# A change to a kernel

A Trainium2 kernel in raw Bass. Each change is traced through the code before it is run; then its result is given, and at the end why.

## The inputs

From the reference program:

~~~python
D_MODEL = 1024
BATCH = 1
SEQ = 512
DEPTH = 2
GRID_W = 64
CTX_LEN = 256
HEAD_DIM = 64
NA_HEADS = 6
NA_DIM = NA_HEADS * HEAD_DIM
NA_ROWS = 8
NA_COLS = 16
NA_QBLOCK = 16
NA_KSPAN = 32
HG_HEADS = 6
HG_DK = 64
HG_DV = 64
HG_DIM = HG_HEADS * HG_DV
HG_CHUNK = 64
CONV_DIM = 256
CONV_WIDTH = 3
MIX_DIM = NA_DIM + HG_DIM + CONV_DIM
N_EXPERTS = 16
EXPERT_DIM = 512
EC_CAPACITY_FACTOR = 2
ROPE_BASE = 10000.0
NORM_EPS = 1e-6
N_MOD = 6
N_A_LAYERS = DEPTH // 2
N_B_LAYERS = DEPTH - N_A_LAYERS
A_HEADS = D_MODEL // (2 * HEAD_DIM)
A_VDIM = 2 * HEAD_DIM
A_QK_WIDTH = A_HEADS * 2 * HEAD_DIM
A_V_WIDTH = A_HEADS * A_VDIM
B_HEADS = D_MODEL // HEAD_DIM
B_WIDTH = B_HEADS * HEAD_DIM
FFN_HIDDEN = 256 * ((8 * D_MODEL // 3 + 255) // 256)
BLOCK_Q = 128
NUM_BUCKETS = 32
MAX_DISTANCE = 128
N_MOD_2 = 9
EPS = 1e-6
_drawn_inputs = setup_inputs
def setup_inputs(seed=0):
    out = dict(first_inputs(seed))
    for name, value in second_inputs(seed + 1).items():
        if name != "x":
            out[name + "_2"] = value
    return out
def setup_inputs(seed=0):
    import zlib
    import numpy as np
    out = dict(_drawn_inputs(seed))
    spreads = {}
    factors = {'na_q_norm': 8.0,
     'na_k_norm': 8.0,
     'na_rpb': 6.395,
     'hg_norm': 3.269,
     'norm_g_2': 7.381,
     'a_lambda_2': 37.638,
     'a_subln_g_2': 25.517,
     'kv_ada_b_2': 7.976,
     'kv_norm_g_2': 8.0,
     'final_g_2': 8.079}
    for name, (base, spread) in spreads.items():
        noise = np.random.default_rng([zlib.crc32(name.encode()), seed]).standard_normal(out[name].shape)
        drawn = base * np.exp(spread * noise) if base else spread * noise
        out[name] = jnp.asarray(drawn.astype(out[name].dtype))
    for name, factor in factors.items():
        out[name] = (out[name] * factor).astype(out[name].dtype)
    return out
~~~

## The kernel

This version passes the check below. Parts that the changes do not touch are left out, as marked.

~~~python
from contextlib import ExitStack
import numpy as np
import concourse.bass as bass
from concourse import mybir
F32 = mybir.dt.float32
I32 = mybir.dt.int32
U32 = mybir.dt.uint32
F32R = mybir.dt.float32r
ALU = mybir.AluOpType
ACT = mybir.ActivationFunctionType
AX = mybir.AxisListType.X
P = 128
# ... lines 13 to 59 left out
def const_columns():
    at, col = {}, 0
    for name, n in [("ident", P), ("ones", P), ("blk", P), ("iota", NLAT), ("ctx0", 1),
# ... lines 63 to 66 left out
CCOL, N_CONST = const_columns()
def constants():
# ... lines 69 to 71 left out
    put("ident", np.eye(P, dtype=np.float32))
    put("ones", np.ones((P, P), np.float32))
# ... lines 74 to 134 left out
MOD_FIRST = {name: sum(n for _, n in MOD_FAMILIES[:i]) for i, (name, _) in enumerate(MOD_FAMILIES)}
N_SHIFT, N_SCALE = 8, 8
class Signal:
    def __init__(self, ctx, nc, name):
        self.sem = ctx.enter_context(nc.semaphore(name))
        self.count = 0
    def reserve(self, n):
        base = self.count
        self.count += n
        return base
def build(nc, wtile, wahead, wmod, wshift, conds, params, consts, rope, onehot, biases, x_in, out, dbg=None, dbg_name="X", upto=99, limit=10 ** 9):
    with ExitStack() as ctx:
# ... lines 147 to 169 left out
        psum = ctx.enter_context(nc.psum_tensor("psum", [P, 8 * 512], F32))
        bank = [psum[:, 512 * i:512 * i + 512] for i in range(8)]
# ... lines 172 to 191 left out
        probsT_ready, probsT_copied = sig("probsT_ready"), sig("probsT_copied")
# ... lines 193 to 243 left out
        cn = lambda name, a, b: con[:, CCOL[name] + a:CCOL[name] + b]
        ident = cn("ident", 0, P)
        ones = cn("ones", 0, P)
        blk = cn("blk", 0, P)
# ... lines 248 to 262 left out
        def stage(flowing=False, **programs):
            start = {e: s.count for e, s in done.items()}
# ... lines 265 to 275 left out
        def chain(eng, s, ins):
            ins.then_inc(s.sem, 1)
            s.reserve(1)
            eng.wait_ge(s.sem, s.count)
# ... lines 280 to 288 left out
        def _(sp):
# ... lines 290 to 312 left out
            def refill(i, count):
                for j in range(count):
# ... lines 315 to 328 left out
        def add_bias(eng, which, width, col, n, bias):
            for w in range(width):
# ... lines 331 to 333 left out
        class Modulation:
            def __init__(self, runs, buffers, crows, steps, ready=0):
                self.jobs = [(MOD_FIRST[name] + i, which, col + i, width) for name, first, n, which, col, width in runs for i in range(first, first + n)]
# ... lines 337 to 340 left out
            def fetch(self, eng):
                nb = len(self.buffers)
                for i, (tile, which, col, width) in enumerate(self.jobs):
# ... lines 344 to 346 left out
            def apply(self, eng, step):
                n, nb = len(self.jobs), len(self.buffers)
                for i, (tile, which, col, width) in enumerate(self.jobs):
                    if i * self.steps // n == step:
# ... lines 351 to 353 left out
                        crows = self.crows[0:2] if width == 2 else self.crows[-1:]
# ... lines 355 to 418 left out
        class LoadedSquares:
            banks, on_gpsimd = (6, 7), False
            def __init__(self):
                self.b_ready, self.b_sum = square_ready.reserve(KT), squares_summed.reserve(1)
                self.b_root = root_ready.count
# ... lines 424 to 433 left out
            def ten(self, eng):
# ... lines 435 to 441 left out
                nc.tensor.matmul(bank[5][:, 0:2], ones[0:DH, :], LAM[0][0:DH, :], start=True, stop=True).then_inc(rel_ready.sem, 1)
# ... lines 443 to 446 left out
                for a, b, w in token_parts(True):
                    mm = nc.tensor.matmul(bank[6 + w][:, 0:b - a], ones, Hv[:, 0, a:b], start=True, stop=True)
# ... lines 449 to 481 left out
        def inverse_root(eng, sums, out, n):
            for dst, src in sums:
                ins = nc.scalar.activation(dst, src, ACT.Ln, bias=cn("eps", 0, 1), scale=1.0 / n)
# ... lines 485 to 487 left out
        class Squares:
            def __init__(self, updated, with_ctx, buffers, banks=(6, 7), last=(1, 1), by_part=False, freed=None, moved=None, taken=0):
# ... lines 490 to 492 left out
                self.direct = [KT - last[w] for _, _, w in self.parts]
# ... lines 494 to 510 left out
            def early(self, eng, k):
                for _, _, w in self.parts:
                    self.one(eng, k, w)
            def one(self, eng, k, w):
                a, b, _ = self.parts[w]
# ... lines 516 to 536 left out
            def ten(self, eng):
                if self.freed is not None:
                    self.freed(eng)
                for a, b, w in self.parts:
                    out = bank[self.banks[w]][:, 0:b - a]
                    if self.direct[w]:
                        eng.wait_ge(square_added.sem, self.b_added + self.added[self.direct[w] - 1, w] + 1)
                        nc.tensor.matmul(out, ones, self.total[w], start=True, stop=False)
                    for k in range(self.direct[w], KT):
                        eng.wait_ge(square_ready.sem, self.b_ready + self.place[k, w] + 1)
                        mm = nc.tensor.matmul(out, ones, self.square(k, w), start=(k == 0), stop=(k == KT - 1))
# ... lines 548 to 612 left out
        def lines(T, at, n, width):
            return [T[:, at + i * width:at + (i + 1) * width] for i in range(n)]
# ... lines 615 to 657 left out
        def project(name, first, n, src, dest, with_ctx, scale=1.0, weights=None, normed=None, beside=None, form=None, loads=None, needs=None, inside=None, more=0, early=None):
# ... lines 659 to 664 left out
            split_high, split_low, passes, _ = weights or weight_parts(g0, n)
# ... lines 666 to 731 left out
        def project_rows(name, first, groups, width, src, dest, n_tok, weights, freed, beside=None, inside=None):
# ... lines 733 to 735 left out
            split_high, split_low, passes, _ = weights
            ob = lambda c, t: (n_tok * c + t) % 8
            before = lambda c, t: n_tok * c + t - 8
            def ten(eng):
# ... lines 740 to 745 left out
                for j in range(n):
                    c, q = divmod(j, 4)
                    for w_part, x_parts in passes(eng, first + j):
                        last = len(x_parts) == 1
                        for t in range(n_tok):
# ... lines 751 to 756 left out
                            for k in range(2):
                                for x in x_parts:
                                    mm = nc.tensor.matmul(bank[ob(c, t)][:, 0:width], src[1][x](2 * q + k, t * P, (t + 1) * P),
                                                          w_part[:, 512 * k:512 * k + width],
# ... lines 761 to 765 left out
            def sca(eng):
                for j in range(n):
# ... lines 768 to 773 left out
                    if j % 4 == 3:
                        eng.wait_ge(tile_used, g0 + j + 1)
                        for t in range(n_tok):
                            nc.scalar.copy(dest(j // 4, t), bank[ob(j // 4, t)][:, 0:width]).then_inc(act_freed.sem, 1)
# ... lines 778 to 792 left out
        def residual(name, src, gate, with_ctx, parts_at, squares, loaded_x=None, rows=None, begun=None):
# ... lines 794 to 798 left out
            split_high, split_low, passes, _ = weights
# ... lines 800 to 802 left out
            def ten(eng):
                for k in range(KT if rows else 0):
                    if k >= 4:
                        eng.wait_ge(tile_normed.sem, normed[1] + k - 3)
                    for t in range(4):
                        mm = nc.tensor.transpose(turned(k)[:, t * P:(t + 1) * P], rows[0](k, t), ident)
# ... lines 809 to 855 left out
        class InputTiles:
# ... lines 857 to 879 left out
            def sca(self, eng, j):
# ... lines 881 to 885 left out
                for a, b, w in self.items[i][2]:
                    ins = nc.scalar.activation(work[:, a:b], bank[4 + w][:, 0:b - a], ACT.Ln, bias=cn("eps", 0, 1), scale=1.0 / DH)
# ... lines 888 to 890 left out
            def squares(self, eng, j):
# ... lines 892 to 894 left out
                tile, _, parts = self.items[i]
# ... lines 896 to 972 left out
        def attention(units, S, ET, stats, sc_sets, odd_on_act=False, outputs=None, moves=None):
# ... lines 974 to 994 left out
            def ten(eng):
# ... lines 996 to 1005 left out
                def turn(u):
                    eng.wait_ge(exp_ready.sem, b_ex + u + 1)
                    for r, tiles in enumerate(rounds(u)):
# ... lines 1009 to 1011 left out
                        for t in tiles:
                            mm = nc.tensor.transpose(bank[tb[r % 2]][:, (t % 4) * P:(t % 4) * P + P], S[u % 2][:, t * P:(t + 1) * P], ident)
                        mm.then_inc(ready.sem, 1)
                def product(u):
# ... lines 1016 to 1021 left out
                    nt, w = units[u]["nk"] // P, units[u]["width"]
                    probs = lambda m, t: ET[u % 2][:, (m * nt + t) * P:(m * nt + t + 1) * P]
                    if turned[u]:
# ... lines 1025 to 1028 left out
                        for m in range(2):
                            mm = nc.tensor.matmul(ob(u)[64 * m:64 * m + 64, P:2 * P], sm(u)[:, m:m + 1].broadcast_to([P, DH]), ident, start=True, stop=True)
# ... lines 1031 to 1089 left out
            def vec(eng):
# ... lines 1091 to 1105 left out
                for u in range(n + 2):
# ... lines 1107 to 1118 left out
                    if u >= 2:
                        x = u - 2
                        w = units[x]["width"]
# ... lines 1122 to 1139 left out
        def neighbourhood(l):
            units = []
            for pair in range(NA_TILES):
                for j in range(NLAT // P):
# ... lines 1144 to 1151 left out
                    units.append(dict(
                        nk=NTOK, width=DH,
# ... lines 1154 to 1156 left out
                        pv=lambda m, t, pair=pair: VN[:, t, (2 * pair + m) * DH:(2 * pair + m + 1) * DH], out=None, dst=Hv[:, pair, j * P:(j + 1) * P]))
            return units
        def context_attention():
            units = []
            for pair in range(NA_TILES):
                for j in range(NCTX // P):
                    base = (T_Q + pair) * NTOK + NLAT + j * P
                    kbase = (T_K + pair) * NTOK + NLAT
                    units.append(dict(
                        nk=NCTX, width=DH,
                        qk=[(o, 0, NCTX, PB[64 * o:64 * o + 64, base:base + P], PB[64 * o:64 * o + 64, kbase:kbase + NCTX]) for o in range(2)],
                        pre=lambda eng, S, bs: nc.vector.tensor_scalar(S, two_banks(bs, NCTX), DH ** -0.5, None, ALU.mult), pre_a=None,
                        pv=lambda m, t, pair=pair: VN[:, NLAT // P + t, (2 * pair + m) * DH:(2 * pair + m + 1) * DH],
                        out=None, dst=Hv[:, pair, NLAT + j * P:NLAT + (j + 1) * P]))
            return units
        def recurrence(l, need_ctx, moved, reload, weights):
            KK = PB[:, 0:6 * NTOK]
            ZZ = PB[:, T_F * NTOK:(T_F + 6) * NTOK]
            one = cn("ones", 0, 1)
            lbcol = lambda c: lbc[:, c:c + 1]
            lbneg = lambda c: lbc[:, 6 + c:7 + c]
            NC = TT
            cells = [(d, i) for d in range(2) for i in range(3)]
            NCELL = len(cells)
            pieces = [(0, 4 * P, 6 * P), (0, 0, 4 * P)] + [(c, 0, NTOK) for c in range(1, NCELL)]
            NPIECE = len(pieces)
            of = lambda k: pieces[k][0]
            piece = lambda tile, k: tile[:, pieces[k][1]:pieces[k][2]]
            query = lambda k: piece(pt(T_HQ + cells[of(k)][1]), k)
            chunks = lambda k: range(pieces[k][1] // P, pieces[k][2] // P)
            kk = lambda c: KK[:, c * NTOK:(c + 1) * NTOK]
            zz = lambda c: ZZ[:, c * NTOK:(c + 1) * NTOK]
            lf = lambda c: X[:, (c % 2) * NTOK:(c % 2 + 1) * NTOK]
            carry = X[:, 2 * NTOK:3 * NTOK]
            WS = [[PB[:, 6 * NTOK:9 * NTOK]] + [PB[:, (9 + b) * NTOK:(10 + b) * NTOK] for b in range(3)],
                  [PB[:, N_PT * NTOK:(N_PT + 3) * NTOK]] + [H[:, KT * NTOK + b * NTOK:KT * NTOK + (b + 1) * NTOK] for b in range(2)] + [small[:, 0:NTOK]]]
            levels = lambda c: [WS[c % 2][0][:, n * NTOK:(n + 1) * NTOK] for n in range(3)]
            padded = lambda c: spare[:, (c % 2) * NTOK:(c % 2 + 1) * NTOK]
            qd, kd = (lambda c: WS[c % 2][1]), (lambda c: WS[c % 2][2])
            qs = lambda c: WS[c % 2][3] if cells[c][0] else zz(c)
            ks = lambda c: zz(c) if cells[c][0] else WS[c % 2][3]
            kT = [small[:, NTOK + b * P:NTOK + (b + 1) * P] for b in range(2)]
            state = [small[:, NTOK + 2 * P + b * DH:NTOK + 2 * P + (b + 1) * DH] for b in range(2)]
            sacc = [small[:, NTOK + 3 * P + b * 2 * P:NTOK + 3 * P + (b + 1) * 2 * P] for b in range(2)]
            decay = lambda d, i, c: modc[:, 144 + (3 * d + i) * TT + c:145 + (3 * d + i) * TT + c]
            halves = (64, 32, 16)
            by = lambda ap, n: ap.rearrange("p (c t) -> p c t", t=n)
            side = lambda ap, m, z: by(ap, 2 * halves[m])[:, :, z * halves[m]:(z + 1) * halves[m]]
            order = [[4, 5, 0, 1, 2, 3], [5, 4, 3, 2, 1, 0]]
            units = [(c, v, order[d][v], d, i) for c, (d, i) in enumerate(cells) for v in range(NC)]
            n = len(units)
            wanted = [need_ctx or ch < NLAT // P for _, _, ch, _, _ in units]
            leads = [v < NC - 1 for _, v, _, _, _ in units]
            upto_w = [sum(wanted[:u]) for u in range(n + 1)]
            upto_l = [sum(leads[:u]) for u in range(n + 1)]
            tok = lambda u: slice(units[u][2] * P, (units[u][2] + 1) * P)
            nw, nl = sum(wanted), sum(leads)
            b_gl, b_gw, b_gk, b_sc = (z.reserve(NPIECE) for z in (gate_log, gate_low, gate_key, scan_ready))
            b_gs = gate_sig.reserve(NPIECE)
            b_gb, b_gf = (z.reserve(NPIECE) for z in (gate_bound, gate_full)) if l else (0, 0)
            b_ex, b_de, b_ce = expo_ready.reserve(4 * NPIECE), decay_ready.reserve(5 * NPIECE), cell_ready.reserve(NPIECE)
            b_sr, b_bc, b_pr, b_or, b_oc = (z.reserve(nw) for z in (scores_ready, between_copied, probs_ready, out_ready, out_copied))
            b_kt, b_kc, b_su, b_st = (z.reserve(nl) for z in (probsT_ready, probsT_copied, sums_ready, state_ready))
            b_cl = between_cleared.reserve(2)
            heads = token_parts(need_ctx)
            b_hs, b_hm, b_hr, b_ht = head_squared.reserve(3), head_summed.reserve(3 * len(heads)), head_read.reserve(3 * len(heads)), head_root.reserve(3)
            last_tok = heads[-1][1]
            b_hd = head_scaled.reserve(3)
            normed = tile_high.reserve(KT), tile_normed.reserve(KT)
            order_k = [0, 1, 2, 6, 7, 3, 4, 5]
            head_work = lambda i, a, b: pt((15, 16, N_PT)[i], a, b)
            TILE_HIGH = {(5, 2): (0, 1), (5, 3): (2, 6), (5, 4): (7, 3)}
            TILE_LOW = {(5, 3): (0, 1), (5, 4): (2, 6), (5, 5): (7, 3)}
            HEAD_SQUARE = {(4, 2): 0, (5, 1): 1}
            HEAD_SUM = {(4, 4): (0, 0), (4, 5): (0, 1), (5, 2): (1, 0), (5, 3): (1, 1)}
            HEAD_APPLY = {(5, 0): 0}
            between = lambda u, o: bank[2 * (upto_w[u] % 2) + o][:, 0:P]
            within = lambda u, o: bank[2 * (upto_w[u] % 2) + o][:, P:2 * P]
            pair_of = lambda x, a: psum[:, 1024 * (x % 2):1024 * (x % 2) + 1024].rearrange("p (o t) -> p o t", o=2)[:, :, a:a + P]
            outb = lambda u: bank[5]
# ... lines 1237 to 1244 stand in the diff
                        eng.wait_ge(cell_ready.sem, b_ce + c + 2)
                    if wanted[u]:
                        x = upto_w[u]
                        if x >= 2:
                            eng.wait_ge(probs_ready.sem, b_pr + x - 1)
                        if d and x - nw // 2 in (0, 1):
                            eng.wait_ge(between_cleared.sem, b_cl + x - nw // 2 + 1)
                        t0 = ch * P
                        for m, half in enumerate(halves):
                            lv = levels(c)[m]
                            keys = padded(c) if m == 2 else lv
                            for base in range(0, P, 2 * half):
                                kb, qb = base + half * d, base + half * (1 - d)
                                row, rows = (kb, half) if m < 2 else (base, 2 * half)
                                for o in range(2):
                                    r = slice(64 * o, 64 * o + 64)
                                    nc.tensor.matmul(between(u, o)[row:row + rows, qb:qb + half], keys[r, t0 + row:t0 + row + rows],
                                                     lv[r, t0 + qb:t0 + qb + half], start=True, stop=True)
                    if leads[u]:
                        x = upto_l[u]
                        if x >= 1:
                            eng.wait_ge(probsT_copied.sem, b_kc + x)
                        nc.tensor.transpose(bank[4][:, 0:P], ks(c)[:, tok(u)], ident).then_inc(probsT_ready.sem, 1)
                    if wanted[u]:
                        for o in range(2):
                            r = slice(64 * o, 64 * o + 64)
                            mm = nc.tensor.matmul(within(u, o), kd(c)[r, tok(u)], qd(c)[r, tok(u)], start=True, stop=True)
                        mm.then_inc(scores_ready.sem, 1)
                def contribution(u):
                    if not leads[u]:
                        return
                    c, v, ch, d, i = units[u]
                    x = upto_l[u]
                    eng.wait_ge(probsT_copied.sem, b_kc + x + 1)
                    if x >= 1:
                        eng.wait_ge(state_ready.sem, b_st + x)
                    for o in range(2):
                        r = slice(64 * o, 64 * o + 64)
                        mm = nc.tensor.matmul(bank[6][r, 0:DH], keysT(u)[:, r], VI[:, ch, (2 * i + o) * DH:(2 * i + o + 1) * DH], start=True, stop=True)
                    mm.then_inc(sums_ready.sem, 1)
                def output(u):
                    if not wanted[u]:
                        return
                    c, v, ch, d, i = units[u]
                    x = upto_w[u]
                    if x >= 1:
                        eng.wait_ge(out_copied.sem, b_oc + x)
                    eng.wait_ge(probs_ready.sem, b_pr + x + 1)
                    if v:
                        eng.wait_ge(state_ready.sem, b_st + upto_l[u])
                    for o in range(2):
                        mm = nc.tensor.matmul(outb(u)[64 * o:64 * o + 64, 0:P], VI[:, ch, (2 * i + o) * DH:(2 * i + o + 1) * DH],
                                              acc(u)[:, o * P:(o + 1) * P], start=True, stop=(v == 0))
                    for o in range(2 if v else 0):
                        r = slice(64 * o, 64 * o + 64)
                        mm = nc.tensor.matmul(outb(u)[r, 0:P], state[v % 2][r, :], qs(c)[r, tok(u)], start=False, stop=True)
                    mm.then_inc(out_ready.sem, 1)
                scores(0)
                contribution(0)
                for u in range(n):
                    c, v = units[u][0:2]
                    if (c, v) in HEAD_SUM and HEAD_SUM[c, v][1] < len(heads):
# ... lines 1307 to 1314 stand in the diff
                    head_sum_in(eng, 2, x - 1)
            def head_sum_in(eng, i, w):
                x = len(heads) * i + w
                a, b, _ = heads[w]
                if w == 0:
                    eng.wait_ge(head_squared.sem, b_hs + i + 1)
                if x:
                    eng.wait_ge(head_read.sem, b_hr + x)
                nc.tensor.matmul(bank[7][:, 0:b - a], blk, head_work(i, a, b), start=True, stop=True).then_inc(head_summed.sem, 1)
            def sca(eng):
                def magnitude(k):
                    key, raw = piece(kk(of(k)), k), piece(zz(of(k)), k)
                    A(eng, nc.scalar.activation(key, raw, ACT.Abs))
                    nc.scalar.activation(key, key, ACT.Exp, scale=-1.0).then_inc(act_step.sem, 1)
                    act_step.reserve(1)
                    return act_step.count
                def logarithm(k, at):
                    key = piece(kk(of(k)), k)
                    eng.wait_ge(act_step.sem, at)
                    nc.scalar.activation(key, key, ACT.Ln, bias=one).then_inc(gate_log.sem, 1)
                def complement(k):
                    key, low = piece(kk(of(k)), k), piece(lf(of(k)), k)
                    eng.wait_ge(gate_key.sem, b_gk + k + 1)
                    if l:
                        nc.scalar.activation(low, low, ACT.Exp)
                    nc.scalar.activation(key, key, ACT.Exp, scale=-1.0).then_inc(gate_sig.sem, 1)
                def bounded(k):
                    low = piece(lf(of(k)), k)
                    eng.wait_ge(gate_bound.sem, b_gb + k + 1)
                    nc.scalar.activation(low, low, ACT.Ln).then_inc(gate_full.sem, 1)
                def level_decay(k, m):
                    c = of(k)
                    d = cells[c][0]
                    lv = piece(levels(c)[m], k)
                    wide = piece(padded(c), k) if m == 2 else lv
                    eng.wait_ge(expo_ready.sem, b_ex + 4 * k + m + 1)
                    nc.scalar.activation(side(lv, m, 1 - d), side(lv, m, 1 - d), ACT.Exp)
                    nc.scalar.activation(side(wide, m, d), side(lv, m, d), ACT.Exp, scale=-1.0).then_inc(decay_ready.sem, 1)
                def near_decay(k):
                    q, key = piece(qd(of(k)), k), piece(kd(of(k)), k)
                    eng.wait_ge(expo_ready.sem, b_ex + 4 * k + 4)
                    nc.scalar.activation(key, q, ACT.Exp, scale=-1.0)
                    nc.scalar.activation(q, q, ACT.Exp).then_inc(decay_ready.sem, 1)
                def far_decay(k):
                    c = of(k)
                    d = cells[c][0]
                    ends = slice(c * TT + chunks(k)[0], c * TT + chunks(k)[-1] + 1)
                    nc.scalar.activation(modc[:, 144 + ends.start:144 + ends.stop], coef[:, ends], ACT.Exp)
                    for t in chunks(k):
                        cols = slice(t * P, (t + 1) * P)
                        ins = nc.scalar.activation(WS[c % 2][3][:, cols], zz(c)[:, cols], ACT.Exp, bias=coef[:, c * TT + t:c * TT + t + 1], scale=1.0 if d else -1.0)
                    A(eng, ins)
                    scan = piece(zz(c), k)
                    nc.scalar.activation(scan, scan, ACT.Exp, scale=-1.0 if d else 1.0).then_inc(decay_ready.sem, 1)
                def keys(u):
                    if leads[u]:
                        x = upto_l[u]
                        eng.wait_ge(probsT_ready.sem, b_kt + x + 1)
                        if x >= 2:
                            eng.wait_ge(sums_ready.sem, b_su + x - 1)
                        nc.scalar.copy(keysT(u), bank[4][:, 0:P]).then_inc(probsT_copied.sem, 1)
                def copy_between(u):
                    if wanted[u]:
                        x = upto_w[u]
                        if x >= 2:
                            eng.wait_ge(out_ready.sem, b_or + x - 1)
                        eng.wait_ge(scores_ready.sem, b_sr + x + 1)
                        nc.scalar.copy(acc(u).rearrange("p (o t) -> p o t", o=2), pair_of(x, 0)).then_inc(between_copied.sem, 1)
                def take(u):
                    c, v, ch, d, i = units[u]
                    if wanted[u] and d == 0:
                        eng.wait_ge(out_ready.sem, b_or + upto_w[u] + 1)
                        nc.scalar.copy(Hv[:, 3 + i, tok(u)], outb(u)[:, 0:P]).then_inc(out_copied.sem, 1)
                def head_square(i):
                    eng.wait_ge(out_copied.sem, b_oc + upto_w[(4 + i) * NC])
                    nc.scalar.activation(head_work(i, 0, last_tok), Hv[:, 3 + i, 0:last_tok], ACT.Square).then_inc(head_squared.sem, 1)
                def head_log(i, w):
                    x = len(heads) * i + w
                    a, b, _ = heads[w]
                    eng.wait_ge(head_summed.sem, b_hm + x + 1)
                    nc.scalar.activation(head_work(i, a, b), bank[7][:, 0:b - a], ACT.Ln, bias=cn("eps", 0, 1), scale=1.0 / DH).then_inc(head_read.sem, 1)
# ... lines 1396 to 1419 left out
                for u in range(n):
                    c, v = units[u][0:2]
                    near, far, third = c + 1 < NCELL, c + 2 < NCELL, c + 3 < NCELL
# ... lines 1423 to 1470 left out
            def vec(eng):
# ... lines 1472 to 1528 left out
                def masked(u):
# ... lines 1530 to 1533 left out
                    mask = cn("masks", d * P, (d + 1) * P).bitcast(I32).unsqueeze(1).broadcast_to([P, 2, P])
# ... lines 1535 to 1587 left out
                for u in range(n):
                    c, v = units[u][0:2]
                    near, far = c + 1 < NCELL, c + 2 < NCELL
# ... lines 1591 to 1643 left out
        class Routing:
# ... lines 1645 to 1671 left out
            def ten(self, eng):
# ... lines 1673 to 1679 left out
                def token_rows(u):
# ... lines 1681 to 1683 left out
                    for k in range(4):
                        mm = nc.tensor.transpose(bank[self.tok_bank[u % 4]][:, k * P:(k + 1) * P], Hv[:, 4 * half + k, t * P:(t + 1) * P], ident)
# ... lines 1686 to 1689 left out
                for t in range(ntt):
                    mm = nc.tensor.matmul(bank[0][:, t * N_EXP:(t + 1) * N_EXP], self.by_expert[:, t * P:(t + 1) * P], cn("fold", 0, N_EXP), start=True, stop=True)
                mm.then_inc(logits_ready.sem, 1)
                eng.wait_ge(aff_ready.sem, self.b_af + 1)
                for t in range(ntt):
                    b, r = (1, 0) if t < NLAT // P else (4, CTX0)
                    mm = nc.tensor.matmul(bank[b][r:r + N_EXP, (t % 4) * P:(t % 4 + 1) * P], self.aff[:, t, :], ident, start=True, stop=True)
# ... lines 1697 to 1700 left out
                for z, src in enumerate((self.token, self.worth)):
                    cols = slice(z * N_EXP, (z + 1) * N_EXP)
                    mm = nc.tensor.matmul(bank[7][0:CAP_LAT, cols], src[0:N_EXP, :], ident[0:N_EXP, 0:N_EXP], start=True, stop=True)
                    if self.with_ctx:
                        mm = nc.tensor.matmul(bank[7][CAP_LAT:self.rows, cols], src[CTX0:CTX0 + N_EXP, 0:CAP_CTX], ident[CTX0:CTX0 + N_EXP, CTX0:CTX0 + N_EXP],
# ... lines 1706 to 1765 left out
        def experts(l, with_ctx, b_no):
# ... lines 1767 to 1785 left out
            AHEAD = 4
# ... lines 1787 to 1789 left out
            split_high, split_low, passes, _ = weight_parts(g0, n_tiles, lambda j: high[j % AHEAD], AHEAD)
# ... lines 1791 to 1806 left out
            def ten(eng):
                routing.ten(eng)
                def rows_turn(e):
                    eng.wait_ge(rows_in[e % 2].sem, b_in[e % 2] + 16 * (e // 2 + 1))
                    for h in range(2):
                        for k in range(4):
                            mm = nc.tensor.transpose(bank[h][:, k * ROWS:k * ROWS + M], XT[e % 2][0:M, (4 * h + k) * P:(4 * h + k + 1) * P], ident[0:M, 0:M])
# ... lines 1814 to 1825 left out
                def hidden_turn(e):
                    eng.wait_ge(hid_ready.sem, b_hi + e + 1)
                    for f in range(4):
                        mm = nc.tensor.transpose(bank[4][:, f * ROWS:f * ROWS + M], HID[0:M, f * P:(f + 1) * P], ident[0:M, 0:M])
# ... lines 1830 to 1925 left out
            def vec(eng):
# ... lines 1927 to 1932 left out
                def spread(g):
                    if g < PAIRS:
                        ins = nc.vector.tensor_scalar(SWL[:, g, :], cn("iota", 0, NLAT), row_lat[:, g:g + 1], None, ALU.is_equal)
                    else:
                        ins = nc.vector.tensor_scalar(SWC[:, g - PAIRS, :], cn("iota", 0, NCTX), row_ctx[:, g - PAIRS:g - PAIRS + 1], None, ALU.is_equal)
# ... lines 1938 to 1978 left out
        def latent_experts(l, with_ctx, b_no):
# ... lines 1980 to 2007 left out
            def ten(eng):
# ... lines 2009 to 2017 left out
                def rows_turn(e):
# ... lines 2019 to 2021 left out
                    for k in range(KT):
                        mm = nc.tensor.transpose(bank[0][:, k * M:(k + 1) * M], XT[e // 2 % 2][r, k * P:(k + 1) * P], ident[r, r])
# ... lines 2024 to 2036 left out
                def hidden_turn(e):
                    eng.wait_ge(hid_ready.sem, b_hi + e + 1)
                    for c in range(2):
                        mm = nc.tensor.transpose(bank[4][:, c * P:(c + 1) * P], hidden[:, c * P:(c + 1) * P], ident)
# ... lines 2041 to 2105 left out
            def vec(eng):
                routing.vec(eng)
                def spread(g):
                    nc.vector.tensor_scalar(one_hot[g % 2], cn("iota", 0, NLAT), row_lat[:, g:g + 1], None, ALU.is_equal).then_inc(spread_ready.sem, 1)
# ... lines 2110 to 2157 left out
        def swiglu(l, s, gate, weights, normed, squares, beside=None, freed=None):
# ... lines 2159 to 2162 left out
            split_high, split_low, passes, _ = weights
# ... lines 2164 to 2255 left out
        def differential(weights, normed, taken):
# ... lines 2257 to 2260 left out
            for h in range(A_HEADS):
                for j in range(4):
# ... lines 2263 to 2275 left out
                    units.append(dict(
                        nk=nk, width=P, pre=pre, pre_a=None, out=out,
# ... lines 2278 to 2299 left out
            def roots(eng, g):
                eng.wait_ge(out_scale.sem, b_sc + g + 1)
                nc.scalar.activation(col(2, g), col(2, g), ACT.Ln, bias=cn("eps12", 0, 1), scale=1.0 / P)
# ... lines 2303 to 2344 left out
        class Forget:
# ... lines 2346 to 2373 left out
            def logarithm(eng):
                eng.wait_ge(forget_taken.sem, 1)
                A(eng, nc.scalar.activation(Forget.t1, Forget.t1, ACT.Exp))
                nc.scalar.activation(Forget.t1, Forget.t1, ACT.Ln, bias=con[0:B_HEADS, CCOL["ones"]:CCOL["ones"] + 1]).then_inc(forget_log.sem, 1)
            def running(eng):
                eng.wait_ge(forget_log.sem, 1)
                V(eng, nc.vector.scalar_tensor_tensor(Forget.t1, Forget.z, 0.0, Forget.t1, ALU.min, ALU.subtract))
                V(eng, nc.vector.tensor_tensor_scan(Forget.t2, con[0:B_HEADS, CCOL["ones"]:CCOL["ones"] + 1].broadcast_to([B_HEADS, NLAT]), Forget.t1, 0.0, ALU.mult, ALU.add))
                nc.vector.tensor_scalar(Forget.z, Forget.t2, -1.0, None, ALU.mult).then_inc(forget_ready.sem, 1)
            def turn(eng):
                eng.wait_ge(forget_ready.sem, 1)
                for j in range(4):
                    mm = nc.tensor.transpose(bank[0][:, j * B_HEADS:(j + 1) * B_HEADS], Forget.t2[:, j * P:(j + 1) * P], ident[0:B_HEADS, 0:B_HEADS])
# ... lines 2387 to 2400 left out
        def forgetting(weights, normed, squares):
# ... lines 2402 to 2407 left out
            for pair in range(B_HEADS // 2):
                for j in range(4):
                    nk = (j + 1) * P
                    def pre(eng, S, bs, pair=pair, j=j, nk=nk):
# ... lines 2412 to 2418 left out
                        causal = cn("causal", 0, P).unsqueeze(1).broadcast_to([P, 2, P])
                        return nc.vector.tensor_tensor(S[:, :, nk - P:nk], S[:, :, nk - P:nk], causal, ALU.add)
                    units.append(dict(
                        nk=nk, width=DH, pre=pre, pre_a=None, out=None, dst=O4[:, pair, j * P:(j + 1) * P],
# ... lines 2423 to 2428 left out
        for l in range(DEPTH):
# ... lines 2430 to 2459 left out
            inside = InputTiles(l, need_ctx, mod_used.count)
# ... lines 2461 to 2478 left out
        if upto >= 20:
# ... lines 2480 to 2512 left out
            b_final = norm_ready.count
# ... lines 2514 to 2551 left out
def lay_out(inputs):
# ... lines 2553 to 2572 left out
    stream = np.concatenate([fam[name] for name, _ in PLAN])
    wmod = np.concatenate([fam[name] for name, _ in MOD_FAMILIES])
# ... lines 2575 to 2587 left out
    put("rel", np.concatenate([a["rel_bias_2"], np.ones((1, A_HEADS), np.float32)]))
# ... lines 2589 to 2605 left out
~~~

## The check

Each version is built for the chip and then run in the instruction-level simulator with its race detector on. The run must end, and the outputs must be finite and agree with the reference within bounds. A version can fail by a data race, a semaphore race, a deadlock, NaN or inf, wrong values, a read of memory that it has not written, or a refusal by the build. The simulator fills memory that was never written with NaN and refuses most reads of bytes that still belong to an earlier tile.

## Change 1, to the kernel above

~~~diff
--- before.py
+++ after.py
@@ -1237,8 +1237,13 @@
             acc = lambda u: sacc[upto_w[u] % 2]
             keysT = lambda u: kT[upto_l[u] % 2]
             def ten(eng):
+                def filler(count, width):
+                    for _ in range(count):
+                        nc.tensor.matmul(bank[7][:, 0:width], ones, cn("ident", 0, width), start=True, stop=True)
                 def scores(u):
                     c, v, ch, d, i = units[u]
+                    if (c, v) in ((0, 0), (0, 2), (1, 0)):
+                        filler(12 if v == 0 and c == 0 else 9, 2 * P)
                     if (c, v) == (0, 0):
                         eng.wait_ge(cell_ready.sem, b_ce + 1)
                     if (c, v) == (0, 2) or c and v == 0:
@@ -1307,8 +1312,12 @@
                         head_sum_in(eng, *HEAD_SUM[c, v])
                     if u + 1 < n:
                         scores(u + 1)
+                    if c < 4 or (c == 4 and v < 4):
+                        filler(1, 2 * P)
                     output(u)
                     if u + 1 < n:
+                        if c < 4 or (c == 4 and v < 4):
+                            filler(1, P)
                         contribution(u + 1)
             def close(eng, x):
                 if 1 <= x < 1 + len(heads):
~~~

### Trace

1. The diff, hunk by hunk.
- Hunk 1, in `ten` of `recurrence`: adds `filler(count, width)`, a TensorE matmul into `bank[7][:, 0:width]` from `ones` and `cn("ident", 0, width)`, `start=True, stop=True`, no semaphore. `scores` calls it with width 256 ahead of the `cell_ready` waits: 12 times at (0,0), 9 times at (0,2) and (1,0).
- Hunk 2, in the unit loop: `filler(1, 256)` before `output(u)` and `filler(1, 128)` before `contribution(u + 1)`, both under `c < 4 or (c == 4 and v < 4)`.

2. Operands. `ones` is [128, 128] of `con`. Does width 256 leave `ident`? It does: `cn` gives columns `CCOL["ident"]` to +256, and `const_columns` lays out `ident` (128), `ones` (128), `blk`, so it reads ident followed by ones, inside `con`. `put("ident", ...)` and `put("ones", ...)` fill both with finite values. The load of `con` is left out; TensorE already reads `ones` in `Squares.ten` and `ident` in `residual.ten`. The output is 256 × 4 = 1024 bytes, within the 2 KiB bank, in PSUM, all operands of one dtype. Legal.

3. Accumulation bits. The Trainium skill, "PSUM — Partial Sum Buffer", states that a starting matmul clears the written-bits of the bank holding its output only. The group left open in `output` (`stop=(v == 0)`, then `start=False`) is in `outb(u)` = bank 5, and no filler is issued inside `output`. `between`/`within` use banks 0 to 3, the transpose bank 4, `contribution` bank 6. Bank 7 holds no open group here, since `head_sum_in` is `start=True, stop=True`.

4. The loop against `head_sum_in`. NC = 6 (each `order` row has six chunks), n = 36, u = 6c + v.
- u = 0: `scores(0)` before the loop gives 12 fillers; then `scores(1)`, two fillers.
- u = 1: `scores(2)` is (0,2), 9 fillers plus two. u = 5: `scores(6)` is (1,0), 9 plus two.
- u = 27 = (4,3): condition true, the last two fillers.
- u = 28 = (4,4): `HEAD_SUM` gives `head_sum_in(eng, 0, 0)`, the first real write of `bank[7][:, 0:b - a]`; `v < 4` is false. u = 29 to 35: no filler.
Total 12 + 9 + 9 + 56 = 86 fillers, all issued before the first head sum.

5. Can a filler meet the ScalarE read in `head_log`? That read of `bank[7][:, 0:b - a]` follows `eng.wait_ge(head_summed.sem, b_hm + x + 1)`, incremented by the head-sum matmul itself. The same skill page states that matmuls start and complete in program order, so all 86 fillers have landed when that increment fires. The head sum starts fresh and overwrites exactly the columns read, so no filler value reaches `head_work`.

6. Write after write on TensorE with no wait. Filler follows filler on the same bytes, and the first head sum follows the filler of u = 27. Program-order completion of matmuls orders these writes. The page warns that writes from different row tiles into one bank collide. Fillers use the full 128 rows, as does the head sum with `blk`. Neighbours that use 64-row tiles (`keys[r, ...]`, `kd(c)[r, ...]`, `state[v % 2][r, :]`) write banks 0 to 3 and 5, never 7. No collision arises from these neighbours.

7. Readers of bank 7 from before the recurrence. The 12 fillers at (0,0) stand ahead of `eng.wait_ge(cell_ready.sem, b_ce + 1)`, so they are TensorE's first instructions of `ten` and nothing in the new lines guards them. Earlier users of bank 7 include `Squares` with `banks=(6, 7)`, and `project_rows`, whose `ob` runs modulo 8 and whose ScalarE copy reads `bank[ob(j // 4, t)]`. In the old code the first bank 7 write came 28 units later. `stage(flowing=False, ...)` records `start = {e: s.count for e, s in done.items()}`, the completion counts of each engine at stage entry. The body of `stage` and the call that launches the recurrence (lines 265 to 275, 1591 to 1643) are left out, so the order at this boundary cannot be read. The printed lines show no bank 7 reader that runs alongside the fillers.

8. Semaphores and liveness. Fillers neither wait nor increment. In `scores` and `output` the name `mm` is still bound to the real matmuls, so `scores_ready`, `out_ready` and `sums_ready` counts are unchanged; no wait is removed and no cycle is added.

9. Weighing. No printed line gives a certain fault: operands are in range and written, no group is broken, and results are never read. The riskiest new access inside the stage is the bank 7 write at u = 27 against the `head_log` read, closed by `c == 4 and v < 4` with the wait on `head_summed`. The remaining exposure is the unguarded run of 12 fillers at stage entry, which would show as a race on bank 7 if an earlier reader were still active. The forecast is a pass, with a data race as the likeliest alternative.

Verdict before the run: it passes the check (chance of passing: 77 in 100).

### Result

The version passed the check. It also gave the right result on a Trainium2 chip.

## Why change 1 passed

A near version failed with a data race:

~~~text
PsumBankConflict: PSUM bank conflict (core 0): Activation READ(psum) and the earlier PE WRITE(psum) both use PSUM bank 4, partitions 0-31, and nothing orders them: the earlier instruction is PE instruction #2004 and engine Activation is only synchronized with PE instructions through #1998.
Prior Instruction I-3930 :  PE Matmult out=[dt.float32@psum_set+2176:[[4096, 128], [1, 128]]] in=[dt.float32@con_set:[[1299, 128], [1, 128]], dt.float32@con_set+128:[[1299, 128], [1, 128]]] start_tensor_calc=True stop_tensor_calc=True tile_size=(128, 128) tile_position=(0, 0) 
[cut]
~~~

From that version to this one:

~~~diff
--- before.py
+++ after.py
@@ -1240,5 +1240,5 @@
                 def filler(count, width):
                     for _ in range(count):
-                        nc.tensor.matmul(bank[4][:, P:P + width], ones, cn("ident", 0, width), start=True, stop=True)
+                        nc.tensor.matmul(bank[7][:, 0:width], ones, cn("ident", 0, width), start=True, stop=True)
                 def scores(u):
                     c, v, ch, d, i = units[u]
@@ -1313,9 +1313,9 @@
                     if u + 1 < n:
                         scores(u + 1)
-                    if c < NCELL - 1:
+                    if c < 4 or (c == 4 and v < 4):
                         filler(1, 2 * P)
                     output(u)
                     if u + 1 < n:
-                        if c < NCELL - 1:
+                        if c < 4 or (c == 4 and v < 4):
                             filler(1, P)
                         contribution(u + 1)
~~~

The fillers are matmuls with no semaphore, so they are safe only in a bank that no other engine touches while they run. The rule comes from the Trainium skill, "PSUM — Partial Sum Buffer": two engines collide on the same bank and quadrant even at disjoint columns. The message applies it.

The near version wrote `bank[4][:, P:P + width]`. The prior instruction I-3930 has `psum_set+2176`, which is 4 × 512 + 128, and width 128, so it is `filler(1, P)`. The message does not print the reader; it is likely `nc.scalar.copy(keysT(u), bank[4][:, 0:P])` in `keys`. That copy waits on `probsT_ready`, raised by the transpose, and later on `sums_ready` from an older `contribution`. The filler is issued after that transpose, so neither wait covers it: ScalarE is synchronized through #1998 and the filler is #2004. The transpose into bank 4 also stands in the passing kernel, ordered by `probsT_ready` and `probsT_copied`.

This version writes `bank[7][:, 0:width]`, whose only printed reader in the recurrence is `head_log`. The guard `c < 4 or (c == 4 and v < 4)` ends the fillers at (4,3), before the first `head_sum_in` at (4,4), and `head_log` waits on `head_summed` from that matmul. Bank 7 with `c < NCELL - 1` would put fillers beside that read at (4,4) and (4,5); not run.

The trace in hindsight. The forecast was right. Steps 4 and 5 decided it: 12 + 9 + 9 + 28 × 2 = 86 fillers, the last at unit 27, all ahead of the head sum at unit 28 whose `head_summed` increment gates `head_log`. Step 2 rested on the left-out load of `con`, and step 7 on the left-out body of `stage` and the call that launches the recurrence. The pass settles step 7's doubt for the simulated run: the race detector reported no earlier reader of bank 7 against the 12 fillers at stage entry. The line that gives that order remains unprinted.

To carry over. When a change adds dummy matmuls that carry no semaphore, list every ScalarE and VectorE access to their whole PSUM bank, not only to their columns. Then check that each such access is ordered with every dummy, for example by a wait on a matmul issued after the last dummy, or by being complete before the first.
